# A change to a kernel

A Trainium2 kernel in raw Bass. Each change is traced through the code before it is run; then its result is given, and at the end why.

## The inputs

From the reference program:

~~~python
D_MODEL = 1024
BATCH = 1
SEQ = 1024
DEPTH = 1
DEC_BATCH = 8
DEC_SEQ = 1
PAST_LEN = 4096
PAGE_SIZE = 128
N_HEADS = 8
HEAD_DIM = 64
ATT_DIM = N_HEADS * HEAD_DIM
CONV_DIM = D_MODEL - ATT_DIM
CONV_GROUPS = 8
CONV_WIDTH = 3
Q_BLOCK = 128
EPS = 1e-6
SB_BIAS_INIT = -8.0
PROJ_WIDTHS = (CONV_DIM, CONV_DIM, CONV_DIM, CONV_DIM, ATT_DIM, ATT_DIM, ATT_DIM, ATT_DIM)
PROJ_DIM = 4 * CONV_DIM + 4 * ATT_DIM
kernel_name = "hymba_shortconv_stickbreaking_decode_step"
_drawn_inputs = setup_inputs
def setup_inputs(seed: int = 0) -> dict:
    key = jax.random.key(seed)
    ks = jax.random.split(key, 20)
    n_pages = PAST_LEN // PAGE_SIZE
    n_used = DEC_BATCH * n_pages
    n_pool = n_used + max(1, n_used // 4)
    f32 = jnp.float32
    D = D_MODEL
    page_table = jax.random.permutation(ks[0], n_pool)[:n_used].reshape(DEC_BATCH, n_pages).astype(jnp.int32)
    return {
        "x_prompt": jax.random.normal(ks[1], (BATCH, SEQ, D), f32),
        "x_sample": jax.random.normal(ks[2], (DEC_BATCH, DEC_SEQ, D), f32),
        "c_prompt": jax.random.normal(ks[3], (BATCH, D), f32),
        "c_sample": jax.random.normal(ks[4], (DEC_BATCH, D), f32),
        "cache_k": jax.random.normal(ks[5], (DEPTH, n_pool, PAGE_SIZE, N_HEADS, HEAD_DIM), f32),
        "cache_v": jax.random.normal(ks[6], (DEPTH, n_pool, PAGE_SIZE, N_HEADS, HEAD_DIM), f32),
        "state_conv": jax.random.normal(ks[7], (DEPTH, DEC_BATCH, CONV_WIDTH - 1, CONV_DIM), f32),
        "page_table": page_table,
        "w_ada": jax.random.normal(ks[8], (DEPTH, D, 3 * D), f32) * (0.5 * D ** -0.5),
        "b_ada": jax.random.normal(ks[9], (DEPTH, 3 * D), f32) * 0.02,
        "g_pre": 1.0 + 0.01 * jax.random.normal(ks[10], (DEPTH, D), f32),
        "w_in": jax.random.normal(ks[11], (DEPTH, D, PROJ_DIM), f32) * D ** -0.5,
        "conv_w": jax.random.normal(ks[12], (DEPTH, CONV_WIDTH, CONV_DIM), f32) * CONV_WIDTH ** -0.5,
        "g_conv": 1.0 + 0.01 * jax.random.normal(ks[13], (DEPTH, CONV_DIM), f32),
        "b_sb": SB_BIAS_INIT + 0.1 * jax.random.normal(ks[17], (DEPTH, N_HEADS), f32),
        "g_attn": 1.0 + 0.01 * jax.random.normal(ks[14], (DEPTH, ATT_DIM), f32),
        "w_out": jax.random.normal(ks[15], (DEPTH, CONV_DIM + ATT_DIM, D), f32) * (CONV_DIM + ATT_DIM) ** -0.5,
        "g_post": 1.0 + 0.01 * jax.random.normal(ks[16], (DEPTH, D), f32),
    }
def setup_inputs(seed=0):
    import zlib
    import numpy as np
    out = dict(_drawn_inputs(seed))
    spreads = {}
    factors = {'g_pre': 4.568, 'g_conv': 8.0, 'b_sb': 7.991, 'g_attn': 8.0, 'g_post': 8.0}
    for name, (base, spread) in spreads.items():
        noise = np.random.default_rng([zlib.crc32(name.encode()), seed]).standard_normal(out[name].shape)
        drawn = base * np.exp(spread * noise) if base else spread * noise
        out[name] = __import__('jax').numpy.asarray(drawn.astype(out[name].dtype))
    for name, factor in factors.items():
        out[name] = (out[name] * factor).astype(out[name].dtype)
    return out
~~~

## The kernel

This version passes the check below. Parts that the changes do not touch are left out, as marked.

~~~python
# ... lines 1 to 4 stand in the diff
BF16 = mybir.dt.bfloat16
F32R = mybir.dt.float32r
I32 = mybir.dt.int32
ALU = mybir.AluOpType
ACT = mybir.ActivationFunctionType
AX_X = mybir.AxisListType.X
P = 128
D = 1024
KT = D // P
SEQ = 1024
TT = SEQ // P
NB = 8
NT = SEQ + NB
NTP = SEQ + 32
CH = NT // 3
HALF = 512
GROUPS = HALF // P
# ... lines 22 to 24 left out
PAGES = 32
NPAIR = PAGES // 2
NQUAD = PAGES // 4
# ... lines 28 to 34 stand in the diff
LAST_PV = 10
SAMPLE_AT = OUT_UNITS - 3
POOL_CONSTS = 9
# ... lines 38 to 41 left out
Q_, K_, V_, GC_, GA_, HC_, CC_, BC_ = range(8)
PART = [4, 5, 6, 3, 7, 0, 2, 1]
# ... lines 44 to 53 left out
R_BA, R_GP, R_CW, R_GC, R_GA, NPAR = 0, 16, 24, 36, 40, 44
# ... lines 55 to 57 left out
SC = HB // 2
# ... lines 59 to 71 left out
SUMMED = {1: 0, 3: 1, 5: 2, 8: 3}
SUMMED_FIRST = {6: 2, 8: 3}
# ... lines 74 to 85 left out
def pieces_at(u):
    i = u // 2
    step, chunk = ("open", "mid")[i] if i < 2 else i % 3, 2 + i // 3
# ... lines 89 to 91 left out
        if slot in slots:
            return parity, slots.index(slot)
    return 0, None
def stick_breaking_mixer(nc, x_prompt, x_sample, c_prompt, c_sample, cache_k, cache_v, state_conv,
# ... lines 96 to 99 left out
    with ctx:
# ... lines 101 to 105 left out
        hT = sb("hT", [P, KT, NTP])
        xT4 = sb("xT4", [P, 4 * 4 * HB])
        ring = sb("ring", [P, 8192])
        wsl = sb("wsl", [P, 4, KT, P])
        wS = sb("wS", [P, 3, HALF])
        stage = sb("stage", [P, 2, SC])
        qT = sb("qT", [P, SEQ])
        kT = sb("kT", [P, NT])
        vN = sb("vN", [P, TT, P])
# ... lines 115 to 121 left out
        oT = sb("oT", [P, SEQ])
# ... lines 123 to 130 left out
        qb = sb("qb", [P, 2, HALF])
# ... lines 132 to 142 left out
        ident = sb("ident", [P, P])
        e32 = sb("e32", [P, 32])
# ... lines 145 to 151 left out
        par = sb("par", [P, NPAR])
        bsb = sb("bsb", [P, NH])
        rows = sb("rows", [64, D])
        stT = sb("stT", [P, GROUPS, NB, 2])
        mods = sb("mods", [P, 2 * KT, 9])
        ss = sb("ss", [P, 32])
        rs = sb("rs", [P, 32])
        half = sb("half", [P, 16])
# ... lines 160 to 166 stand in the diff
        yT = xy
        T1, T2, T3, T4 = [xT4[:, 4 * HB * i:4 * HB * (i + 1)].rearrange("p (k c) -> p k c", k=4) for i in range(4)]
        S1, S2, S4 = [wS[:, i, :].rearrange("p (k c) -> p k c", k=4) for i in range(3)]
        p5, u2 = stage[:, 0, :], stage[:, 1, :]
        qsP = wS[:, 0, :]
        gp = gab[:, 0:D]
        gp_end = wS[:, 1:3, :].rearrange("p a c -> p (a c)")
        vT = av[:, :, :].rearrange("p a c -> p (a c)")
        kN = oT[:, :].rearrange("p (t c) -> p t c", t=TT)
        gps = rows[0:NB, :]
        kS, vS = rows[32:32 + NB, 0:HALF], rows[32:32 + NB, HALF:D]
        pages = rows[NB:NB + 1, 0:NB * PAGES].bitcast(I32)
        q_rows = nc.dram_tensor("q_rows", (NB, HALF), F32, kind="Internal").ap()
        gp_row = nc.dram_tensor("gp_row", (1, D), F32, kind="Internal").ap()
        y_parts = nc.dram_tensor("y_parts", (2, GROUPS - 1, P, SEQ), F32, kind="Internal").ap()
# ... lines 182 to 187 stand in the diff
            return BX if k == 0 else Z if g < GROUPS - 1 else BY
        BANK = {1: BX, 2: BX, 5: BV, 3: BV, 6: BY, 7: BY, 4: BY}
        c_in = sem("c_in"); small_in = sem("small_in"); gate_in = sem("gate_in")
        x_in = [sem(f"x_in{i}") for i in range(2)]
        ada_full = [sem(f"ada_full{i}") for i in range(3)]
        w_full = [sem(f"w_full{i}") for i in range(4)]
# ... lines 194 to 198 left out
        par_full = sem("par_full"); par_copied = sem("par_copied")
        ssq = sem("ssq"); var_ready = sem("var_ready"); rstd_ready = sem("rstd_ready")
        x_scaled = sem("x_scaled"); xT_full = sem("xT_full")
        xT_act = sem("xT_act"); xT_dve = sem("xT_dve"); xT_sdve = sem("xT_sdve")
        ada_ps = sem("ada_ps"); ada_copied = sem("ada_copied")
        mod_ps = sem("mod_ps"); h_ready = sem("h_ready")
        qs_ps = sem("qs_ps"); qs_copied = sem("qs_copied")
        gate_ps = sem("gate_ps"); gate_step = sem("gate_step")
        step_dve = sem("step_dve")
        pj_full = sem("pj_full"); pj_free = sem("pj_free")
        qk_full = sem("qk_full"); qk_free = sem("qk_free")
# ... lines 210 to 217 left out
        q_out = sem("q_out"); q_full = [sem(f"q_full{k}") for k in range(2)]
# ... lines 219 to 233 left out
        wo_full = [sem(f"wo_full{k}") for k in range(KT)]; xr_full = [sem(f"xr_full{i}") for i in range(4)]
# ... lines 235 to 243 left out
        xs = bcb[0:NB, 0:D]
# ... lines 245 to 272 left out
        def ada_cols(lo, n):
            return adaA[:, lo:lo + n] if lo < 2048 else adaB[:, lo - 2048:lo - 2048 + n]
        w_v = w_in.rearrange("a (k p) (s g c) -> s g p (a k) c", p=P, s=8, g=GROUPS)
# ... lines 276 to 281 left out
        def _(sp_e):
            def bcast(ap, n):
                return ap.to_broadcast([P, n])
            ada_v = w_ada.rearrange("a (k p) (n c) -> n p (a k) c", p=P, c=HALF)
            x_v = x_prompt.rearrange("b (h t p) d -> h p (b t) d", p=P, h=2)
            ADA_FREE = {3: 2, 4: 1, 5: 4, 7: 5}
            def load_ada(n, src):
# ... lines 289 to 306 stand in the diff
            sp_e.dma_start(bb, bcast(b_ada[:, 2048:3072], D)).then_inc(gate_in, 16)
            load_ada(5, ada_v[4])
            sp_e.wait_ge(small_in, 16 * N_SMALL)
            sp_e.wait_ge(qs_ps, 1)
# ... lines 311 to 315 left out
            def load_pair(dst, cache, numbers, full):
                for j in range(2):
                    src = cache[0][bass.ds(numbers[1 - j], 1)].rearrange("a p h d -> (a p) (h d)")
                    sp_e.dma_start(dst[:, j, :], src).then_inc(full, 16)
# ... lines 320 to 325 left out
            def load_q(g, k):
                sp_e.dma_start(qb[:, k, :], q_rows[bass.ds(2 * g + k, 1), :].to_broadcast([P, HALF])).then_inc(q_full[k], 16)
# ... lines 328 to 337 left out
            def body(g, first, last):
                if not first:
                    sp_e.wait_ge(prod_ready, 32 * g - 16)
                    load_q(g, 0)
                for t in range(SLOTS):
                    for p in pairs_at(t):
                        numbers = pair_numbers(2 * g + p // 16, 2 * (p % 16))
                        if not (first and p < 4):
# ... lines 346 to 356 stand in the diff
                        load_q(g, 1)
                    if first and t == 18:
                        sp_e.wait_ge(ada_ps, 6)
# ... lines 360 to 364 left out
                    if not first and t == 6:
                        for b, src in enumerate((gcb, gab)):
# ... lines 367 to 372 left out
                    if t == 10:
                        sp_e.wait_ge(pj_free, PJ * g + 2)
                        sp_e.dma_start(v_prompt.rearrange("a b (t p) (g h) d -> g (a b) p t (h d)", p=P, g=GROUPS)[
                            bass.ds(g, 1)].rearrange("a b p t c -> (a b p) t c"), vN[:, :, :]).then_inc(vout, 16)
# ... lines 377 to 411 left out
            sp_e.dma_start(gp_end, gp_row.to_broadcast([P, D])).then_inc(gp_in, 16)
# ... lines 413 to 430 left out
            for t in range(TT):
# ... lines 432 to 436 left out
                else:
                    sp_e.dma_start(y_v[t][:, 0:HALF], yo(t)[:, 0:HALF]).then_inc(y_out[t % 2], 16)
                    sp_e.wait_ge(y_ready, TT + 1)
                    sp_e.dma_start(y_v[t][:, HALF:D], yo(t)[:, HALF:D]).then_inc(y_out[t % 2], 16)
                if t + 4 <= TT:
                    load_residual(t + 4)
                if t == TT - 2:
# ... lines 444 to 447 left out
                    sp_e.dma_start(conv_prompt[0, 0], qb[0:2, 0, :]).then_inc(out_done, 16)
# ... lines 449 to 454 left out
        def _(pool):
            pool.memset(ident[:, :], 0.0).then_inc(pool_const, 1)
            pool.memset(tri, -1.0).then_inc(pool_const, 1)
            pool.memset(half[:, :], -0.5).then_inc(pool_const, 1)
# ... lines 459 to 461 left out
            pool.affine_select(out=ident[:, :], in_=ident[:, :], compare_op=ALU.not_equal, fill=1.0, base=0,
                               pattern=[[-1, P]], channel_multiplier=1).then_inc(pool_const, 1)
            pool.affine_select(out=tri, in_=tri, compare_op=ALU.is_ge, fill=0.0, base=0,
                               pattern=[[-1, P]], channel_multiplier=1).then_inc(pool_const, 1)
            pool.affine_select(out=unseen[:, :], in_=unseen[:, :], compare_op=ALU.is_ge, fill=0.0, base=0,
# ... lines 467 to 474 stand in the diff
                if not (first and k == 0):
                    pool.wait_ge(d_a, 2 * g + k)
                pool.tensor_tensor(zb[:, :].rearrange("p (h r) -> p h r", h=NH), zd[:, k],
                                   bsb[:, :].unsqueeze(2).to_broadcast([P, NH, PAGES]), ALU.add).then_inc(d_zb, 1)
# ... lines 479 to 490 left out
            def weight_sum(g, pair, step):
# ... lines 492 to 495 left out
                if step == 0:
                    pool.wait_ge(w_full[b], 16 * (2 * g + 1 + pair // 2))
                    pool.wait_ge(q_out, 16)
# ... lines 499 to 501 left out
                if step == 1:
                    pool.wait_ge(w_full[a], 16 * (2 * g + 1 + pair // 2))
# ... lines 504 to 514 left out
            def body(g, first, last):
                for t in range(SLOTS):
# ... lines 517 to 520 left out
                    for p in pairs_at(t):
                        if p % 16 == 0:
                            pool.wait_ge(q_full[p // 16], 16 * g + 16)
# ... lines 524 to 526 left out
                        pool.tensor_tensor(
                            prod[:, p % 2].rearrange("p (j c) -> p j c", j=2), kring[:, p % 4],
                            qb[:, p // 16].unsqueeze(1).to_broadcast([P, 2, HALF]), ALU.mult).then_inc(prod_ready, 1)
# ... lines 530 to 551 left out
            pool.tensor_tensor(rs[:, 0:16], ss[:, 0:16], half[:, 0:16], ALU.pow).then_inc(ss_rstd, 1)
            for t in range(TT):
                if t == TT - 2:
                    pool.wait_ge(ss_var, 2)
                    pool.tensor_tensor(rs[0:NB, 16:18], ss[0:NB, 16:18], half[0:NB, 0:2], ALU.pow).then_inc(ss_rstd, 1)
                if t == TT - 1:
                    pool.wait_ge(s_var, 1)
                    pool.tensor_tensor(rs[0:NB, 22:23], ss[0:NB, 22:23], half[0:NB, 0:1], ALU.pow).then_inc(s_rstd, 1)
                pool.wait_ge(m_var, t + 1)
                pool.tensor_tensor(rs[:, 20 + t % 2:21 + t % 2], ss[:, 20 + t % 2:21 + t % 2],
                                   half[:, 0:1], ALU.pow).then_inc(m_rstd, 1)
        @block.scalar
        def _(act):
            def run(out, in_, func, done, **kw):
                nc.scalar.activation(out, in_, func, **kw).then_inc(done, 1)
            act.preload_act_table_set(ACT_SET)
            act.dma_start(xs, x_sample.rearrange("b l d -> (b l) d")).then_inc(small_in, 16)
# ... lines 569 to 587 left out
            act.dma_start(bsb[:, :], b_sb.to_broadcast([P, NH])).then_inc(small_in, 16)
            act.dma_start(pages[:, :], page_table.rearrange("(a b) n -> a (b n)", a=1)).then_inc(small_in, 16)
            for t in range(TT):
                if t % 4 == 0:
                    act.wait_ge(x_in[t // 4], 16)
                if t >= 2:
                    act.wait_ge(ssq, t - 1)
                run((tmp if t % 2 else hcb)[:, 0:D], xy[:, t, :], ACT.Square, ssq, accum_out=ss[:, t:t + 1])
            act.wait_ge(ssq, TT)
            act.wait_ge(small_in, 16 * N_SMALL)
# ... lines 598 to 616 stand in the diff
            def load_w(g, part, slot):
                act.dma_start(wsl[:, slot, :, :], w_v[PART[part]][bass.ds(g, 1)].rearrange("a p k c -> (a p) k c"))\
                    .then_inc(w_full[slot], 16)
            def evac_qk(g, m):
                act.wait_ge(qk_full, m + 1)
                if m == 0:
                    load_w(g, V_, 2)
                    load_w(g, BC_, 3)
                if m == 2:
# ... lines 626 to 632 stand in the diff
                else:
                    run(kT[:, CH * (m - 3):CH * (m - 2)], src[:, 0:CH], ACT.Copy, qk_free)
            def value_rows_copy(g, first, c):
# ... lines 636 to 638 left out
                run(vN[:, 4 * c:4 * (c + 1), :], ps[:, Z + 2, :].rearrange("p (t c) -> p t c", t=4), ACT.Copy, pj_free)
            def evac_st(g, i, j):
                n, pair, c0 = CHUNKS * g - 2 + i, i // 2, SC * (i % 2)
                first, last = g == 0, g == GROUPS - 1
                src = ps[:, BANK[j], 0:SC]
# ... lines 644 to 725 left out
            def sample_columns(g):
                act.wait_ge(bconv_ready, g + 1)
                part = lambda dst: dst[:, bass.ds(g, 1), :].rearrange("p a s -> p (a s)")
# ... lines 729 to 754 left out
            def body(g, first, last):
                for t in range(SLOTS + 1):
                    u = t - 8
                    if 0 <= u < NU:
# ... lines 759 to 762 left out
                        run(rise[:, u % 2, lo:QC], ps[:, Z + u % 3, 0:QC - lo], ACT.Relu, rise_ready,
                            bias=bsh[:, bass.ds(2 * g + head, 1)])
# ... lines 765 to 846 left out
        def _(v):
            links = [0]
            def link(ins, base=None):
                links[0] += 1
                ins.then_inc(step_dve, 1)
                v.wait_ge(step_dve, links[0] if base is None else base + links[0])
# ... lines 853 to 855 left out
            v.memset(hT[:, :, SEQ:NTP], 0.0).then_inc(dve_const, 1)
# ... lines 857 to 866 left out
            v.tensor_reduce(own[:, :], ident[:, :].rearrange("p (a i) -> p i a", i=NH), AX_X, ALU.add)\
                .then_inc(dve_const, 1)
            v.wait_ge(dve_const, 12)
            v.tensor_reduce(pick[:, :], e32[:, :].rearrange("p (q h) -> p q h", q=BATCH), AX_X, ALU.add)\
# ... lines 871 to 873 left out
            v.scalar_tensor_tensor(cwk, cnat, 0.0, cwk, ALU.min, ALU.subtract).then_inc(c_w, 1)
            v.wait_ge(c_act, 4)
# ... lines 876 to 914 stand in the diff
                cols = slice(HALF * n, HALF * (n + 1))
                gs = 3 * n
# ... lines 917 to 919 left out
                v.tensor_tensor(gps[:, cols], ps[0:NB, DB, :], bb[0:NB, cols], ALU.add).then_inc(gate_step, 1)
                v.wait_ge(gate_step, gs + 1)
                v.tensor_tensor(gps[:, cols], gps[:, cols], gp[0:NB, cols], ALU.mult).then_inc(gate_step, 1)
                v.wait_ge(gate_step, gs + 2)
                v.wait_ge(gate_ps, 2 * n + 2)
                v.tensor_tensor(bb[:, cols], ps[:, OB, :], bb[:, cols], ALU.add).then_inc(gate_step, 1)
                v.wait_ge(gate_step, gs + 3)
                v.tensor_tensor(gp[:, cols], gp[:, cols], bb[:, cols], ALU.mult).then_inc(gp_done, 1)
                if n == 1:
                    v.memset(ssa[:, :], 0.0).then_inc(gate_step, 1)
                    v.wait_ge(gate_step, 7)
# ... lines 931 to 937 stand in the diff
                v.tensor_tensor(T2, b22, T1, ALU.subtract).then_inc(t_sum, 1)
                v.wait_ge(t_sum, 3)
                v.tensor_tensor(T4, b21, T2, ALU.subtract).then_inc(t_sum, 1)
            def value_weight_sum(g, step):
                n = PAIRS * g
                a11, a12 = wsl[:, 2, 0:4, :], wsl[:, 2, 4:8, :]
                a21, a22 = wsl[:, 3, 0:4, :], wsl[:, 3, 4:8, :]
                if step == 0:
                    v.wait_ge(w_full[3], 16 * (2 * g + 1))
                    v.wait_ge(q_out, 16)
# ... lines 948 to 950 left out
                if step == 1:
                    v.wait_ge(w_full[2], 16 * (2 * g + 1))
# ... lines 953 to 963 left out
            def product_sum(g, first, i, j):
                n, pair, c1 = CHUNKS * g - 2 + i, i // 2, HB + SC * (i % 2)
                src = ps[:, BANK[j], 0:SC]
# ... lines 967 to 971 left out
                if j == 3:
# ... lines 973 to 977 left out
                    else:
                        v.tensor_tensor((vT, gcb, hcb)[pair - 1][:, c1:c1 + SC], src, u2, ALU.add).then_inc(d_c12, 1)
                else:
                    v.wait_ge(e_p5, n + 1)
                    off = c1 + (2 if pair == 3 else 0)
                    v.tensor_tensor((kT, bcb, gab, ub)[pair][:, off:off + SC], src, p5, ALU.add).then_inc(d_c22, 1)
            def body(g, first, last):
# ... lines 985 to 988 left out
                def decode_log_weights(k):
                    v.wait_ge(ms_full, MS * g + (M_CUM1 if k else M_CUM0) + 1)
                    v.wait_ge(d_sp, 2 * g + k + 1)
                    bank = cumulate_bank(g, k)
# ... lines 993 to 997 left out
                    v.tensor_tensor(zb[:, :], ps[:, bank, 0:256], zb[:, :], ALU.add).then_inc(ms_free, 1)
                for t in range(SLOTS):
# ... lines 1000 to 1006 left out
                    chunk = (SUMMED_FIRST if first else SUMMED).get(t)
                    if u > 0 and u % 6 == 0:
                        chunk = 3 + u // 6
# ... lines 1010 to 1109 left out
            def out_copy(g):
                v.wait_ge(pv_done, NU * (g + 1))
                v.wait_ge(o_free, g + 1)
                v.tensor_copy(oT[:, QC:2 * QC], ps[:, OB, :]).then_inc(ob_ready, 1)
# ... lines 1114 to 1122 left out
            v.tensor_scalar(ss[:, 0:16], ps[:, MB, 0:16], 1.0 / HALF, EPS, ALU.mult, ALU.add).then_inc(ss_var, 1)
            def decode_rows():
# ... lines 1125 to 1138 left out
                v.tensor_tensor(blk(6), blk(4), samp[:, 2], ALU.mult).then_inc(e_ysT, 1)
                v.tensor_tensor(blk(7), blk(5), samp[:, 3], ALU.mult).then_inc(e_ysT, 1)
                v.wait_ge(conv_ps, 1)
                lk(v.tensor_copy(om[0:NB, :], ps[0:NB, DB, :]))
                v.tensor_copy(qb[0:2, 0, :], ps[0:2, MB, :]).then_inc(conv_sb, 1)
# ... lines 1144 to 1147 left out
            def sample_mix():
# ... lines 1149 to 1151 left out
                v.scalar_tensor_tensor(sA, sB, rs[0:NB, 17:18], sA, ALU.mult, ALU.add).then_inc(s_mix, 1)
            def sample_var():
                v.wait_ge(s_sq, 1)
                v.tensor_scalar(ss[0:NB, 22:23], ss[0:NB, 28:29], EPS, None, ALU.add).then_inc(s_var, 1)
            def sample_out():
                v.wait_ge(s_rstd, 1)
                lk(v.scalar_tensor_tensor(sA, sA, rs[0:NB, 22:23], gps, ALU.mult, ALU.mult))
                v.wait_ge(xr_full[TT % 4], 16 * (TT // 4 + 1))
                v.tensor_tensor(sA, sA, residual_of(TT)[0:NB, :], ALU.add).then_inc(ys_ready, 1)
            v.wait_ge(ss_rstd, 1)
            for n in range(OUT_UNITS):
# ... lines 1163 to 1175 left out
                v.scalar_tensor_tensor(mm_(t)[:, half_cols], ps[:, 2 * (n % 3) + 1, :], rs[:, 8 + t:9 + t],
                                       ma(t)[:, half_cols], ALU.mult, ALU.add).then_inc(m_ready, 1)
# ... lines 1178 to 1192 left out
                for cols in ([slice(0, D)] if t < TT - 1 else [slice(0, HALF), slice(HALF, D)]):
# ... lines 1194 to 1196 left out
                    v.tensor_tensor(yo(t)[:, cols], yo(t)[:, cols], residual[:, cols], ALU.add).then_inc(y_ready, 1)
        @block.tensor
        def _(pe):
            def mm(out, l, r, start, stop):
                return nc.tensor.matmul(out, l, r, start=start, stop=stop, skip_group_check=True)
            pe.wait_ge(pool_const, POOL_CONSTS)
            pe.wait_ge(c_silu, 1)
            for k in range(KT):
                last = nc.tensor.transpose(ps[:, MB, 9 * k:9 * k + 9], cwk[:, P * k:P * (k + 1)], ident[0:9, 0:9])
            last.then_inc(cT_full, 1)
            pe.wait_ge(small_in, 16 * N_SMALL)
            nc.tensor.transpose(ps[:, DB, 0:NPAR], parN, ident[0:NPAR, 0:NPAR])
            for g in range(GROUPS):
                last = nc.tensor.transpose(ps[:, DB, 64 + 16 * g:80 + 16 * g], stN[:, g, :], ident[0:16, 0:16])
            last.then_inc(par_full, 1)
            pe.wait_ge(dve_const, 13)
# ... lines 1213 to 1253 stand in the diff
                else:
                    pe.wait_ge(qs_copied, 2)
                strips(DB, lambda k: cT[:, k, :], 5 + 2 * n).then_inc(ada_ps, 1)
            def gate_sums(n):
                pe.wait_ge(ada_copied, 5 + n)
# ... lines 1259 to 1277 stand in the diff
                        if not first:
                            pe.wait_ge(a_ready, NU * g)
                    else:
                        pe.wait_ge(d_c12, CHUNKS * g + 2)
                        pe.wait_ge(pj_free, PJ * g + 1)
                    for j in range(4):
                        t = 4 * c + j
                        last = nc.tensor.transpose(ps[:, Z + 2, P * j:P * (j + 1)], vT[:, P * t:P * (t + 1)], ident[:, :])
                    last.then_inc(pj_full, 1)
# ... lines 1287 to 1295 stand in the diff
                    if k == 0:
                        pe.wait_ge(e_c11, CHUNKS * g + 3)
                    elif last_:
                        pe.wait_ge(e_c21, CHUNKS * g + 6)
                    bank = cumulate_bank(g, k)
                    mm(ps[:, bank, 0:256], ntri[:, :].bitcast(F32), spd[:, :], True, True)
                    mm(ps[:, bank, 256:512], nones[:, 0:1].to_broadcast([P, P]), spd[:, :], True, True).then_inc(ms_full, 1)
# ... lines 1303 to 1307 left out
                def scores(u):
                    t, b0, nb, _ = UNITS[u]
                    if u == 0 and first:
                        pe.wait_ge(qk_free, 6)
# ... lines 1312 to 1334 left out
                def outputs(u):
# ... lines 1336 to 1342 left out
                    cols = slice(P * (t % 4), P * (t % 4 + 1))
# ... lines 1344 to 1350 left out
                def key_rows(n):
# ... lines 1352 to 1358 left out
                    if n < 2:
                        for j in range(4):
                            last = nc.tensor.transpose(ps[:, OB, P * j:P * (j + 1)],
                                                       kT[:, P * (4 * n + j):P * (4 * n + j + 1)], ident[:, :])
                    else:
                        pe.wait_ge(d_c12, CHUNKS * g + 2)
                        nc.tensor.transpose(ps[0:NB, OB, 0:P], kT[:, SEQ:NT], ident[:, :])
# ... lines 1366 to 1376 stand in the diff
                        if first and t == 6 and at == 0:
                            gate_sums(1)
                    if t == 7:
# ... lines 1380 to 1389 stand in the diff
                    if u < NU and u % 2 == 0:
                        scores(u)
# ... lines 1392 to 1396 left out
                    if u < NU:
                        for i, j, ks in pieces_at(u)[0]:
                            product(g, i, j, ks)
# ... lines 1400 to 1423 left out
            def product(g, i, j, ks=range(4)):
# ... lines 1425 to 1428 left out
                if ks[0] == 0:
                    if j == 1:
                        if s == 0:
                            pe.wait_ge(w_full[a], 16 * (2 * g + 1 + pair // 2))
                        if opens:
                            pe.wait_ge(qk_free, 5)
# ... lines 1435 to 1438 left out
                    if j == 5:
                        if opens:
                            pe.wait_ge(qk_free, 6)
# ... lines 1442 to 1562 left out
def kernel(**inputs):
# ... lines 1564 to 1570 left out
    for name in _INS:
        a = _np.ascontiguousarray(inputs[name])
        arrays[f"in_{name}_dram"] = a
        args.append(nc.dram_tensor(f"in_{name}_dram", a.shape, _mybir.dt.from_np(a.dtype), kind="ExternalInput").ap())
    for i, shape in enumerate(_OUTS):
        args.append(nc.dram_tensor(f"out_{i}_dram", shape, _mybir.dt.float32, kind="ExternalOutput").ap())
# ... lines 1577 to 1579 left out
~~~

## The check

Each version is built for the chip and then run in the instruction-level simulator with its race detector on. The run must end, and the outputs must be finite and agree with the reference within bounds. A version can fail by a data race, a semaphore race, a deadlock, NaN or inf, wrong values, a read of memory that it has not written, or a refusal by the build. The simulator fills memory that was never written with NaN and refuses most reads of bytes that still belong to an earlier tile.

## Change 1, to the kernel above

~~~diff
--- before.py
+++ after.py
@@ -1,4 +1,5 @@
 from contextlib import ExitStack
+import itertools
 import concourse.bass as bass
 from concourse import mybir
 F32 = mybir.dt.float32
@@ -28,7 +29,7 @@
 EPS = 1e-6
 CLAMP = 40.0
 HIDE = -2.0 ** 100
-ADA_AT = (8, 16)
+SLAB = (0, 2, 1, 3)
 OUT_UNITS = 2 * TT
 WO_ORDER = [0, 4, 1, 5, 2, 6, 3, 7]
 LAST_QUADS = (1, 3, 5, 7, 8, 9)
@@ -160,7 +161,11 @@
         kring = ring[:, 0:4096].rearrange("p (s j c) -> p s j c", s=4, j=2)
         vring = ring[:, 4096:8192].rearrange("p (s j c) -> p s j c", s=4, j=2)
         ada_slot = [ring[:, 4096 * i:4096 * (i + 1)].rearrange("p (k c) -> p k c", k=KT) for i in range(2)]
-        ada_slot.append(wsl[:, :, :, :].rearrange("p s k c -> p (s k c)").rearrange("p (k c) -> p k c", k=KT))
+        slab_tiles = [qT[:, :], kT[:, 0:SEQ], vN[:, :, :].rearrange("p t c -> p (t c)"), oT[:, :]]
+        def ada_rows(slot, k):
+            if slot < 2:
+                return ada_slot[slot][:, k, :]
+            return slab_tiles[k // 2][:, HALF * (k % 2):HALF * (k % 2 + 1)]
         def ada_at(n):
             return {0: (0, 1), 1: (1, 1), 2: (2, 1), 3: (1, 2), 4: (0, 2), 5: (1, 3), 7: (1, 4)}[n]
         xy = xT4[:, 0:TT * D].rearrange("p (t d) -> p t d", t=TT)
@@ -182,6 +187,7 @@
         ps = ctx.enter_context(nc.psum_tensor("ps", [P, 8, HALF], F32))
         Z, OB, PJB, DB, MB = 0, 3, 4, 6, 7
         BX, BV, BY = PJB, PJB + 1, MB
+        QK_BANK = (Z, Z + 1, Z + 2, PJB, PJB + 1, MB)
         def pool_sums(g, pair):
             return 3 * g - 1 + (pair if pair == 0 else pair - 1)
         def cumulate_bank(g, k):
@@ -289,18 +295,22 @@
                 if n in ADA_FREE:
                     sp_e.wait_ge(ada_ps, ADA_FREE[n])
                 slot = ada_at(n)[0]
-                sp_e.dma_start(ada_slot[slot], src).then_inc(ada_full[slot], 16)
+                if slot < 2:
+                    sp_e.dma_start(ada_slot[slot], src).then_inc(ada_full[slot], 16)
+                else:
+                    for i, tile in enumerate(slab_tiles):
+                        sp_e.dma_start(tile.rearrange("p (k c) -> p k c", k=2), src[:, 2 * i:2 * i + 2, :])\
+                            .then_inc(ada_full[slot], 16)
             sp_e.dma_start(cnat[0:1, :], c_prompt).then_inc(c_in, 16)
             sp_e.dma_start(cnat[1:9, :], c_sample).then_inc(c_in, 16)
             sp_e.dma_start(xy[:, 0:4, :], x_v[0]).then_inc(x_in[0], 16)
             sp_e.dma_start(xy[:, 4:8, :], x_v[1]).then_inc(x_in[1], 16)
-            load_ada(0, ada_v[0])
-            load_ada(1, ada_v[1])
-            load_ada(2, ada_v[2])
-            load_ada(3, ada_v[3])
-            sp_e.wait_ge(ada_ps, 3)
-            for s in range(2):
-                sp_e.dma_start(wsl[:, s, :, :], w_v[PART[s]][0]).then_inc(w_full[s], 16)
+            load_ada(0, ada_v[SLAB[0]])
+            load_ada(1, ada_v[SLAB[1]])
+            sp_e.dma_start(wsl[:, 0, :, :], w_v[PART[0]][0]).then_inc(w_full[0], 16)
+            load_ada(2, ada_v[SLAB[2]])
+            load_ada(3, ada_v[SLAB[3]])
+            sp_e.dma_start(wsl[:, 1, :, :], w_v[PART[1]][0]).then_inc(w_full[1], 16)
             load_ada(4, w_in[0, :, 2048:2560].rearrange("(k p) c -> p k c", p=P))
             sp_e.dma_start(conv_sample[0, :, 0, :], state_conv[0, :, 1, :]).then_inc(out_done, 16)
             sp_e.dma_start(gp, bcast(g_post, D)).then_inc(gate_in, 16)
@@ -346,11 +356,6 @@
                             sp_e.wait_ge(prod_ready, 32 * g + p - 3)
                         load_pair(kring[:, p % 4], cache_k, numbers, k_full[p % 4])
                     if first and t == 1:
-                        sp_e.wait_ge(qs_copied, 2)
-                        sp_e.dma_start(q_rows, qsP[0:NB, :]).then_inc(q_out, 16)
-                        sp_e.wait_ge(q_out, 16)
-                        load_q(g, 0)
-                        load_q(g, 1)
                         load_ada(7, ada_v[5])
                     if not first and t == 3:
                         sp_e.wait_ge(prod_ready, 32 * g)
@@ -467,8 +472,10 @@
                                pattern=[[-1, P]], channel_multiplier=1).then_inc(pool_const, 1)
             pool.affine_select(out=ident_b[:, :], in_=ident_b[:, :], compare_op=ALU.not_equal, fill=1.0, base=0,
                                pattern=[[-1, P]], channel_multiplier=1).then_inc(pool_const, 1)
-            pool.wait_ge(var_ready, 2)
-            pool.tensor_tensor(rs[:, 0:TT], ss[:, 0:TT], half[:, 0:TT], ALU.pow).then_inc(rstd_ready, 1)
+            pool.wait_ge(var_ready, 1)
+            pool.tensor_tensor(rs[:, 0:4], ss[:, 0:4], half[:, 0:4], ALU.pow).then_inc(rstd_ready, 1)
+            pool.wait_ge(var_ready, 3)
+            pool.tensor_tensor(rs[:, 4:TT], ss[:, 4:TT], half[:, 4:TT], ALU.pow).then_inc(rstd_ready, 1)
             pool.tensor_tensor(rs[0:NB, TT:TT + 1], ss[0:NB, TT:TT + 1], half[0:NB, 0:1], ALU.pow).then_inc(rstd_ready, 1)
             def decode_scores(g, k, first):
                 pool.wait_ge(red_done, 32 * g + 16 * (k + 1))
@@ -598,19 +605,23 @@
             run(tmp[0:NB, 0:D], xs, ACT.Square, ssq, accum_out=ss[0:NB, TT:TT + 1])
             def ada_copy(n):
                 act.wait_ge(ada_ps, n + 1)
-                run(ada_cols(HALF * n, HALF), ps[:, PJB + n % 2, :], ACT.Copy, ada_copied)
+                run(ada_cols(HALF * SLAB[n], HALF), ps[:, PJB + n % 2, :], ACT.Copy, ada_copied)
             for n in range(2):
                 ada_copy(n)
-            for n in range(0, 2 * KT, 2):
-                if n in ADA_AT:
-                    ada_copy(2 + ADA_AT.index(n))
-                act.wait_ge(xT_full, n + 1)
-                run(hT[:, n // 2, 0:HALF], ps[:, n % 4, :], ACT.Copy, xT_act)
+            for k in range(KT):
+                act.wait_ge(xT_full, KT + k + 1)
+                run(hT[:, k, HALF:SEQ], ps[:, k % 4, :], ACT.Copy, xT_act)
+            ada_copy(2)
             ada_copy(3)
             act.wait_ge(qs_ps, 1)
             run(qsP, ps[:, DB, :], ACT.Copy, qs_copied, scale=HD ** -0.5)
             act.wait_ge(qs_ps, 2)
             run(qsP[0:NB, :], ps[0:NB, DB, :], ACT.Copy, qs_copied)
+            act.wait_ge(qs_copied, 2)
+            act.dma_start(q_rows, qsP[0:NB, :]).then_inc(q_out, 16)
+            act.wait_ge(q_out, 16)
+            for k in range(2):
+                act.dma_start(qb[:, k, :], q_rows[k:k + 1, :].to_broadcast([P, HALF])).then_inc(q_full[k], 16)
             def gate_strips(n):
                 act.wait_ge(ada_ps, 5 + n)
                 run(ada_cols(HALF * (4 + n), HALF), ps[:, DB, :], ACT.Copy, ada_copied)
@@ -626,7 +637,7 @@
                     load_w(g, GC_, 0)
                 if m == 5:
                     load_w(g, GA_, 1)
-                src = ps[:, PJB + m % 2, :]
+                src = ps[:, QK_BANK[m], :]
                 if m < 3:
                     n = CH if m < 2 else SEQ - 2 * CH
                     run(qT[:, CH * m:CH * m + n], src[:, 0:n], ACT.Copy, qk_free, scale=HD ** -0.5)
@@ -876,39 +887,61 @@
             v.tensor_tensor(cwk, cnat, cwk, ALU.mult).then_inc(c_silu, 1)
             v.wait_ge(cT_full, 1)
             v.tensor_copy(cT[:, :, 0:9], ps[:, MB, 0:9 * KT].rearrange("p (k c) -> p k c", k=KT)).then_inc(cT_copied, 1)
+            def row_scales(t0):
+                for t in range(t0, t0 + 4):
+                    v.tensor_scalar(xy[:, t, :], xy[:, t, :], rs[:, t:t + 1], None, ALU.mult).then_inc(x_scaled, 1)
+            v.wait_ge(ssq, 4)
+            v.tensor_scalar(ss[:, 0:4], ss[:, 0:4], 1.0 / D, EPS, ALU.mult, ALU.add).then_inc(var_ready, 1)
+            v.wait_ge(rstd_ready, 1)
+            row_scales(0)
             v.wait_ge(par_full, 1)
             v.tensor_copy(par[:, :], ps[:, DB, 0:NPAR]).then_inc(par_copied, 1)
             v.tensor_copy(stT[:, :, :, :], ps[:, DB, 64:64 + 64].rearrange("p (g b w) -> p g b w", g=GROUPS, b=NB))\
                 .then_inc(par_copied, 1)
+            for k in range(KT):
+                v.wait_ge(xT_full, k + 1)
+                v.tensor_copy(hT[:, k, 0:HALF], ps[:, k % 4, :]).then_inc(xT_dve, 1)
             v.wait_ge(ssq, TT + 1)
-            v.tensor_scalar(ss[:, 0:TT], ss[:, 0:TT], 1.0 / D, EPS, ALU.mult, ALU.add).then_inc(var_ready, 1)
+            v.tensor_scalar(ss[:, 4:TT], ss[:, 4:TT], 1.0 / D, EPS, ALU.mult, ALU.add).then_inc(var_ready, 1)
             v.tensor_scalar(ss[0:NB, TT:TT + 1], ss[0:NB, TT:TT + 1], 1.0 / D, EPS, ALU.mult, ALU.add)\
                 .then_inc(var_ready, 1)
-            v.wait_ge(rstd_ready, 2)
-            for t in range(TT):
-                v.tensor_scalar(xy[:, t, :], xy[:, t, :], rs[:, t:t + 1], None, ALU.mult).then_inc(x_scaled, 1)
+            v.wait_ge(rstd_ready, 3)
+            row_scales(4)
             v.tensor_scalar(xs, xs, rs[0:NB, TT:TT + 1], None, ALU.mult).then_inc(x_scaled, 1)
-            for n in range(1, 2 * KT, 2):
-                v.wait_ge(xT_full, n + 1)
-                v.tensor_copy(hT[:, n // 2, HALF:SEQ], ps[:, n % 4, :]).then_inc(xT_dve, 1)
-            v.wait_ge(xT_full, 2 * KT + 1)
-            v.tensor_copy(hT[:, :, SEQ:NT], ps[:, MB, 128:128 + NB * KT].rearrange("p (k b) -> p k b", k=KT))\
-                .then_inc(xT_sdve, 1)
-            v.wait_ge(mod_ps, 1)
             mps = ps[:, MB, 256:256 + 9 * 2 * KT].rearrange("p (k c) -> p k c", c=9)
-            link(v.tensor_tensor(mods[:, :, :], mps, par[:, R_BA:R_BA + 16].unsqueeze(2).to_broadcast([P, 16, 9]), ALU.add))
-            link(v.tensor_scalar(mods[:, KT:, :], mods[:, KT:, :], 1.0, None, ALU.add))
-            link(v.tensor_tensor(mods[:, KT:, :], mods[:, KT:, :],
-                                 par[:, R_GP:R_GP + 8].unsqueeze(2).to_broadcast([P, KT, 9]), ALU.mult))
-            v.wait_ge(xT_act, KT)
-            v.wait_ge(xT_sdve, 1)
-            link(v.tensor_tensor(hT[:, :, SEQ:NT], hT[:, :, SEQ:NT], mods[:, KT:, 1:9], ALU.mult))
-            v.tensor_tensor(hT[:, :, SEQ:NT], hT[:, :, SEQ:NT], mods[:, 0:KT, 1:9], ALU.add).then_inc(h_ready, 1)
-            for c in range(3):
+            def modulation(a):
+                v.wait_ge(mod_ps, a + 1)
+                sh, sc = slice(4 * a, 4 * a + 4), slice(KT + 4 * a, KT + 4 * a + 4)
+                bias = lambda at: par[:, R_BA + at.start:R_BA + at.stop].unsqueeze(2).to_broadcast([P, 4, 9])
+                link(v.tensor_tensor(mods[:, sc, :], mps[:, sc, :], bias(sc), ALU.add))
+                link(v.tensor_scalar(mods[:, sc, :], mods[:, sc, :], 1.0, None, ALU.add))
+                v.tensor_tensor(mods[:, sh, :], mps[:, sh, :], bias(sh), ALU.add)
+                link(v.tensor_tensor(mods[:, sc, :], mods[:, sc, :],
+                                     par[:, R_GP + 4 * a:R_GP + 4 * a + 4].unsqueeze(2).to_broadcast([P, 4, 9]), ALU.mult))
+            def modulate_samples(a):
+                ks, cols = slice(4 * a, 4 * a + 4), slice(SEQ, NT)
+                link(v.tensor_tensor(hT[:, ks, cols], hT[:, ks, cols], mods[:, KT + 4 * a:KT + 4 * a + 4, 1:9], ALU.mult))
+                v.tensor_tensor(hT[:, ks, cols], hT[:, ks, cols], mods[:, ks, 1:9], ALU.add).then_inc(h_ready, 1)
+            def modulate(a, c):
                 cols = slice(CH * c, min(CH * (c + 1), SEQ))
-                for k in range(KT):
+                for k in range(4 * a, 4 * a + 4):
                     v.tensor_scalar(hT[:, k, cols], hT[:, k, cols], mods[:, KT + k, 0:1], mods[:, k, 0:1],
                                     ALU.mult, ALU.add).then_inc(h_ready, 1)
+            modulation(0)
+            v.wait_ge(xT_dve, KT)
+            modulate(0, 0)
+            v.wait_ge(xT_full, 2 * KT + 1)
+            v.tensor_copy(hT[:, :, SEQ:NT], ps[:, DB, 128:128 + NB * KT].rearrange("p (k b) -> p k b", k=KT))\
+                .then_inc(xT_sdve, 1)
+            v.wait_ge(xT_sdve, 1)
+            modulate_samples(0)
+            v.wait_ge(xT_act, KT)
+            modulate(0, 1)
+            modulate(0, 2)
+            modulation(1)
+            modulate_samples(1)
+            for c in range(3):
+                modulate(1, c)
             link(v.tensor_scalar(bsh[:, :], bsb[:, :], -CLAMP, None, ALU.add))
             PRO = links[0]
             def gates(n):
@@ -931,7 +964,7 @@
             def channel_sums():
                 b11, b12 = hT[:, 0:4, 0:HB], hT[:, 0:4, HB:NT]
                 b21, b22 = hT[:, 4:8, 0:HB], hT[:, 4:8, HB:NT]
-                v.wait_ge(h_ready, 1 + 3 * KT)
+                v.wait_ge(h_ready, 2 + 3 * KT)
                 v.tensor_tensor(T1, b12, b11, ALU.subtract).then_inc(t_sum, 1)
                 v.tensor_tensor(T3, b22, b12, ALU.subtract).then_inc(t_sum, 1)
                 v.wait_ge(t_sum, 2)
@@ -1213,41 +1246,15 @@
             pe.wait_ge(cT_copied, 1)
             def strips(bank, lhs, n):
                 slot, fill = ada_at(n)
-                pe.wait_ge(ada_full[slot], 16 * fill)
+                pe.wait_ge(ada_full[slot], 16 * fill if slot < 2 else 64)
                 for k in range(KT):
                     j = k % 4
-                    last = mm(ps[32 * j:32 * j + 32, bank, :], lhs(k), ada_slot[slot][:, k, :], k < 4, k >= 4)
+                    last = mm(ps[32 * j:32 * j + 32, bank, :], lhs(k), ada_rows(slot, k), k < 4, k >= 4)
                 return last
             def ada(n):
                 if n >= 2:
                     pe.wait_ge(ada_copied, n - 1)
                 strips(PJB + n % 2, lambda k: cT[:, k, :], n).then_inc(ada_ps, 1)
-            ada(0)
-            ada(1)
-            pe.wait_ge(x_scaled, TT + 1)
-            for n in range(2 * KT):
-                if n in ADA_AT:
-                    ada(2 + ADA_AT.index(n))
-                if n >= 4:
-                    pe.wait_ge(xT_dve if n % 2 else xT_act, (n - 4) // 2 + 1)
-                for j in range(4):
-                    last = nc.tensor.transpose(ps[:, n % 4, P * j:P * (j + 1)],
-                                               xy[:, 4 * (n % 2) + j, P * (n // 2):P * (n // 2 + 1)], ident[:, :])
-                last.then_inc(xT_full, 1)
-            ada(3)
-            for k in range(KT):
-                last = nc.tensor.transpose(ps[:, MB, P + NB * k:P + NB * (k + 1)], xs[:, P * k:P * (k + 1)],
-                                           ident[0:NB, 0:NB])
-            last.then_inc(xT_full, 1)
-            pe.wait_ge(ada_copied, 4)
-            pe.wait_ge(xT_sdve, 1)
-            for k in range(2 * KT):
-                last = mm(ps[:, MB, 256 + 9 * k:265 + 9 * k], ada_cols(P * k, P), e32[:, 0:9], True, True)
-            last.then_inc(mod_ps, 1)
-            pe.wait_ge(h_ready, 1)
-            pe.wait_ge(par_copied, 2)
-            strips(DB, lambda k: hT[:, k, SEQ:NTP], 4).then_inc(qs_ps, 1)
-            pe.wait_ge(ada_copied, 4)
             def gate_strips(n):
                 if n:
                     pe.wait_ge(gate_step, 3)
@@ -1259,19 +1266,74 @@
                 mm(ps[0:NB, DB, :], e32[:, 1:9], ada_cols(2048 + HALF * n, HALF), True, True).then_inc(gate_ps, 1)
                 mm(ps[:, OB, :], e32[:, 0:1].to_broadcast([P, P]), ada_cols(2048 + HALF * n, HALF), True, True)\
                     .then_inc(gate_ps, 1)
+            def turn_rows(m):
+                h, k = divmod(m, KT)
+                if m >= 4:
+                    pe.wait_ge(xT_act if m >= 4 + KT else xT_dve, (m - 4) % KT + 1)
+                for j in range(4):
+                    last = nc.tensor.transpose(ps[:, k % 4, P * j:P * (j + 1)], xy[:, 4 * h + j, P * k:P * (k + 1)],
+                                               ident[:, :])
+                last.then_inc(xT_full, 1)
+            def mod_sums(a):
+                pe.wait_ge(ada_copied, 2 * a + 2)
+                for k in itertools.chain(range(4 * a, 4 * a + 4), range(KT + 4 * a, KT + 4 * a + 4)):
+                    last = mm(ps[:, MB, 256 + 9 * k:265 + 9 * k], ada_cols(P * k, P), e32[:, 0:9], True, True)
+                last.then_inc(mod_ps, 1)
+            def project_qk(m, a):
+                part, chunk = divmod(m, 3)
+                if part == Q_:
+                    pe.wait_ge(h_ready, (4, 9, 13, 18, 22, 26)[3 * a + chunk])
+                if chunk == 0 and a == 0:
+                    pe.wait_ge(w_full[part], 16)
+                for k in range(4 * a, 4 * a + 4):
+                    last = mm(ps[:, QK_BANK[m], 0:CH], wsl[:, part, k, :], hT[:, k, CH * chunk:CH * (chunk + 1)],
+                              k == 0, k == KT - 1)
+                if a:
+                    last.then_inc(qk_full, 1)
+            def query_rows():
+                pe.wait_ge(qs_copied, 1)
+                mm(ps[0:NB, DB, :], e32[:, 0:NB], qsP, True, True).then_inc(qs_ps, 1)
+            pe.wait_ge(x_scaled, 4)
+            for m in range(KT):
+                turn_rows(m)
+            ada(0)
+            ada(1)
+            pe.wait_ge(x_scaled, TT + 1)
+            for m in range(KT, KT + 4):
+                turn_rows(m)
+            mod_sums(0)
+            for m in range(KT + 4, 2 * KT):
+                turn_rows(m)
+            pe.wait_ge(par_copied, 2)
+            for k in range(KT):
+                last = nc.tensor.transpose(ps[:, DB, P + NB * k:P + NB * (k + 1)], xs[:, P * k:P * (k + 1)],
+                                           ident[0:NB, 0:NB])
+            last.then_inc(xT_full, 1)
+            pe.wait_ge(xT_act, 5)
+            project_qk(0, 0)
+            ada(2)
+            pe.wait_ge(xT_act, 6)
+            project_qk(1, 0)
+            ada(3)
+            pe.wait_ge(xT_act, 7)
+            project_qk(2, 0)
+            mod_sums(1)
+            pe.wait_ge(ada_copied, 4)
+            project_qk(3, 0)
+            project_qk(4, 0)
+            pe.wait_ge(h_ready, 14)
+            strips(DB, lambda k: hT[:, k, SEQ:NTP], 4).then_inc(qs_ps, 1)
+            project_qk(5, 0)
+            query_rows()
+            project_qk(0, 1)
+            gate_strips(0)
+            project_qk(1, 1)
+            project_qk(2, 1)
+            gate_sums(0)
+            for m in range(3, 6):
+                project_qk(m, 1)
+            gate_strips(1)
             def body(g, first, last_):
-                def project_qk(m):
-                    part, chunk = divmod(m, 3)
-                    if part == Q_:
-                        pe.wait_ge(h_ready, 1 + KT * (chunk + 1))
-                    if chunk == 0:
-                        pe.wait_ge(w_full[part], 16)
-                    if m >= 2:
-                        pe.wait_ge(qk_free, m - 1)
-                    for k in range(KT):
-                        last = mm(ps[:, PJB + m % 2, 0:CH], wsl[:, part, k, :], hT[:, k, CH * chunk:CH * (chunk + 1)],
-                                  k == 0, k == KT - 1)
-                    last.then_inc(qk_full, 1)
                 def value_rows(c):
                     if c == 0:
                         pe.wait_ge(e_c11, CHUNKS * g + 2)
@@ -1287,9 +1349,6 @@
                 def misc_ready(n):
                     if not (first and n == 0):
                         pe.wait_ge(ms_free, MS * g + n)
-                def query_rows():
-                    pe.wait_ge(qs_copied, 1)
-                    mm(ps[0:NB, DB, :], e32[:, 0:NB], qsP, True, True).then_inc(qs_ps, 1)
                 def cumulate(k):
                     misc_ready(M_CUM1 if k else M_CUM0)
                     pe.wait_ge(d_sp, 2 * g + k + 1)
@@ -1366,11 +1425,8 @@
                         last = nc.tensor.transpose(ps[0:NB, OB, P:2 * P], vT[:, SEQ:NT], ident[:, :])
                     last.then_inc(ms_full, 1)
                 for t in range(8):
-                    if first and t < 6:
-                        project_qk(t)
-                    if first and t == 0:
-                        query_rows()
                     if first and t == 6:
+                        pe.wait_ge(qk_free, 6)
                         mm(ps[:, BY, 0:SC], ident[:, :], hT[:, 0, 0:SC], True, True)
                     for at, code in enumerate(EARLY_FIRST.get(t, ()) if first else EARLY[t]):
                         product(g, code // 10, code % 10)
@@ -1380,10 +1436,6 @@
                         value_rows(0)
                         key_rows(0)
                         product(g, 4, 1)
-                    if first and t in (1, 5):
-                        gate_strips(t // 5)
-                    if first and t == 2:
-                        gate_sums(0)
                     page_values(t)
                 for t in range(8, SLOTS + 2):
                     u = t - 8
~~~

### Trace

Step 1, inventory.
- Header: `itertools` imported; `ADA_AT` replaced by `SLAB = (0, 2, 1, 3)`.
- Third ada slot moves from `wsl` to `qT`, `kT`, `vN`, `oT` through `ada_rows`.
- `QK_BANK` gives banks 0, 1, 2, 4, 5, 7.
- SP: slab loads become four DMAs; weight loads lose `wait_ge(ada_ps, 3)`; the `q_rows` round trip leaves SP.
- Pool: pow split in two, `rstd_ready` total 3.
- ACT: copies the second half of hT (`xT_act`), slab-ordered ada copies, the q round trip, new source banks in `evac_qk`.
- DVE: row scales in two groups, first-half copies (`xT_dve`), modulation per half of k, `h_ready` renumbered; `channel_sums` waits 26.
- PE: prologue rewritten, Q/K groups split into halves a=0 and a=1, all moved ahead of `body`; a `qk_free` 6 wait at t=6.

Step 2, slab 2. Each tile offers 1024 columns: `qT` SEQ, `kT[:, 0:SEQ]`, `vN` 8*128, `oT` SEQ. Rows k=0,1 go to tile 0 and k=6,7 to tile 3 in both the loader and `ada_rows`. Four DMAs give 64, and `16 * fill if slot < 2 else 64` asks for 64. The first ACT write of `qT` follows `qk_full` 1, posted by project_qk(0,1), later on PE than ada(2). Whether a startup tile in omitted lines 245-272 aliases these four cannot be seen.

Step 3, slots 0 and 1. Loads 0 and 4 use slot 0, with load 4 after `ada_ps` 1. Loads 1, 3, 5, 7 use slot 1, after `ada_ps` 2, 4 and 5 for the last three. PE posts ada(0..3) as 1..4 and gate_strips(0) as 5, so each refill follows its reader. `kring` shares slot 0; SP still waits `qs_ps` 1, posted by strips 4. `wsl` no longer holds ada rows, so the removed wait on 3 guarded nothing that remains.

Step 4, slab order. ada_copy(0), (1) write columns 0:512 and 1024:1536. mod_sums(0) waits `ada_copied` 2 and reads k=0..3 and 8..11, exactly those columns. mod_sums(1) waits 4 and reads 512:1024 and 1536:2048. Correct columns.

Step 5, statistics. DVE waits `ssq` 4, scales ss 0:4 and posts `var_ready` 1; Pool posts `rstd_ready` 1; four row scales give `x_scaled` 4. Squares t=0..3 have finished reading xy by then. The second part: `ssq` 9, `var_ready` 3, `rstd_ready` 3, `x_scaled` 9. PE's waits of 4 and TT+1=9 match.

Step 6, transposes in banks 0..3. turn_rows(4) waits `xT_dve` 1, m=8 waits 5, m=11 waits 8, m=12 waits `xT_act` 1, m=15 waits 4. Each is the evacuation of the bank's previous content. DVE waits `xT_full` 1..8, ACT waits 9..16, and the xs transposes post 17, which DVE awaits as 2*KT+1. project_qk(0,0) takes bank 0 after `xT_act` 5 (k=4), bank 1 after 6, bank 2 after 7.

Step 7, `h_ready`. modulate(0,0) gives 4, samples(0) 5, (0,1) 9, (0,2) 13, samples(1) 14, then 18, 22, 26. The table (4, 9, 13, 18, 22, 26) agrees, chunk 2's sample columns being done at 5 and 14. Strips 4 waits 14, the channel sums 26. modulate(0,1) crosses column 512 into ACT's copies, and `wait_ge(xT_act, KT)` stands before it.

Step 8, can the prologue deadlock? PE at project_qk(0,0) needs `h_ready` 4, hence `mod_ps` 1 and `xT_dve` 8, both from earlier PE work. `h_ready` 9 needs `xT_full` 17 and `xT_act` 8, whose transposes are already issued. ACT reaches ada_copy(2) after its eight copies, none of which needs ada(2). mod_sums(1) needs ada_copy(3), whose strips precede it. No cycle.

Step 9, are split groups broken by another start? Groups stay open in banks 0, 1, 2, 4, 5, 7. After project_qk(0,0), ada(2) and ada(3) use banks 4 and 5 before groups 3 and 4 open, and `ada_copied` 4 clears them. mod_sums(1) uses bank 7 before group 5 opens. Later prologue users are DB=6 and OB=3. The Trainium skill's PSUM page says a `first_mm` clears bits over its whole bank; none lands in an open one.

Step 10, collisions in banks 7 and 6. Group 5 writes bank 7 columns 0:344, over mps at 256. It follows `h_ready` 14, after modulation(1) has read mps. mod_sums(1) follows `h_ready` 13, after modulation(0). In DB, xs transposes follow `par_copied` 2, and strips 4 follows 14, after the `xT_sdve` copy.

Step 11, the unsignalled instruction. `v.tensor_tensor(mods[:, sh, :], mps[:, sh, :], bias(sh), ALU.add)` carries no increment. Could its write be read too early, or could its read of bank 7 meet group 5? The next DVE instruction is linked and waited on. The VectorE queue is strict FIFO, and the VectorE page of the Trainium skill says the next op does not start until the pipe empties, while warning that a direct read-after-write is unsafe unless a semaphore or an intervening op is present. Here both a later op and a wait on it stand before any reader of the shift, and `h_ready` 14 is posted later still. It holds if the checker carries in-order completion within DVE, as it must for PE's `last.then_inc`.

Step 12, q round trip. ACT waits `qs_copied` 2, writes `q_rows`, waits `q_out` 16, then loads qb rows 0 and 1, each 16 on `q_full[k]`. That is what Pool awaits at g=0. SP's next load_q waits `prod_ready`, later than Pool's wait, so increments from two queues stay ordered. query_rows posts `qs_ps` 2 before ACT rewrites `qsP[0:NB]`. SP's pair loads up to t=1 need no `prod_ready`, since load_q formerly came after them.

Step 13, Q/K evacuation. `evac_qk` reads `QK_BANK[m]` after `qk_full` m+1, and PE posts m=0..5 in order. GC_ replaces Q weights after `qk_full` 3, GA_ replaces K weights after 6. With six banks no `qk_free` wait is needed inside. Products on bank 4 wait for 5 (group 3 is free at 4), j=5 waits 6, and BY=7 is opened at t=6 behind the new `wait_ge(qk_free, 6)`.

Step 14, gates. gate_strips(0) waits `qs_copied` 2, gate_sums(0) `ada_copied` 5, gate_strips(1) `gate_step` 3. All Q/K groups ACT might evacuate first are either issued earlier or do not depend on these waits. DVE's first product sum is at t=6, so gates(0) should not need the PE body; its call site is left out.

Step 15, weighing. No printed line shows a fault. The riskiest new access is group 5 writing bank 7 over mps, closed by `pe.wait_ge(h_ready, 14)`. What remains is the unsignalled shift add and unseen aliases of the four slab tiles. The forecast is a pass.

Verdict before the run: it passes the check (chance of passing: 76 in 100).

### Result

The version passed the check. It also gave the right result on a Trainium2 chip.

## Why change 1 passed

A near version failed with a data race:

~~~text
PsumBankConflict: PSUM bank conflict (core 0): DVE READ(ps) and the earlier PE WRITE(ps) both use PSUM bank 7, partitions 0-31, and nothing orders them: the earlier instruction is PE instruction #104 and engine DVE is only synchronized with PE instructions through #85.
Prior Instruction I-12237 :  PE Matmult out=[dt.float32@ps_set+3728:[[4096, 128], [1, 8]]] in=[dt.float32@ident_set:[[128, 8], [1, 8]], dt.float32@bcb_set+256:[[1032, 8], [1, 128]]] start_tensor_calc=True stop_tensor_calc=True is_transpose=True tile_size=(32, 128) tile_position=(0, 0) 
[cut]
~~~

From that version to this one:

~~~diff
--- before.py
+++ after.py
@@ -932,5 +932,5 @@
             modulate(0, 0)
             v.wait_ge(xT_full, 2 * KT + 1)
-            v.tensor_copy(hT[:, :, SEQ:NT], ps[:, MB, 128:128 + NB * KT].rearrange("p (k b) -> p k b", k=KT))\
+            v.tensor_copy(hT[:, :, SEQ:NT], ps[:, DB, 128:128 + NB * KT].rearrange("p (k b) -> p k b", k=KT))\
                 .then_inc(xT_sdve, 1)
             v.wait_ge(xT_sdve, 1)
@@ -1305,6 +1305,7 @@
             for m in range(KT + 4, 2 * KT):
                 turn_rows(m)
+            pe.wait_ge(par_copied, 2)
             for k in range(KT):
-                last = nc.tensor.transpose(ps[:, MB, P + NB * k:P + NB * (k + 1)], xs[:, P * k:P * (k + 1)],
+                last = nc.tensor.transpose(ps[:, DB, P + NB * k:P + NB * (k + 1)], xs[:, P * k:P * (k + 1)],
                                            ident[0:NB, 0:NB])
             last.then_inc(xT_full, 1)
@@ -1322,5 +1323,4 @@
             project_qk(4, 0)
             pe.wait_ge(h_ready, 14)
-            pe.wait_ge(par_copied, 2)
             strips(DB, lambda k: hT[:, k, SEQ:NTP], 4).then_inc(qs_ps, 1)
             project_qk(5, 0)
~~~

The place where this could most easily have broken is the set of xs transposes, which PE issues after `mod_sums(0)`. `mod_sums(0)` posts `mod_ps` 1. DVE then runs `modulation(0)`, which reads `mps` in `MB`, bank 7, while PE goes on without waiting for DVE.

The near version wrote the xs transposes to `ps[:, MB, P + NB * k...]`. Its message shows this write at offset 3728 = 7*512 + 144, which is k=2. DVE was ordered with PE only through #85, likely the `mod_ps` increment, while the transpose is #104. The DVE read is cut off, but is likely `modulation(0)` reading `mps`. Disjoint columns do not help: the Trainium skill's PSUM page makes the bank and the 32-partition quadrant the unit of collision.

Here the transposes go to `DB`, bank 6. DVE's earlier reads there are the `par` and `stT` copies. They are closed by `pe.wait_ge(par_copied, 2)`, now placed before the transposes. DVE's copy out follows `xT_full` 17, and the next PE write to the bank, strips 4, follows `pe.wait_ge(h_ready, 14)`. In bank 7 the next PE write is `mod_sums(1)`. It follows the `h_ready` 13 wait in `project_qk(2, 0)`, which comes after the reads of `modulation(0)`.

The trace in hindsight. The forecast was right. Step 10 decided it: "xs transposes follow `par_copied` 2", with 13 and 14 closing bank 7. Step 15 named group 5 over `mps` as the riskiest access; the near run shows that the xs transposes beside `modulation(0)` were the place that had broken, and step 10 covers their new bank in one sentence.

Left-out lines carried the aliasing of the slab tiles in step 2, the pair loads up to t=1 in step 12, and in step 14 the call site of `gates` and "DVE's first product sum is at t=6", an inference from `SUMMED_FIRST`, since the body lines that act on it are left out. The pass settles these for the checker, along with the unsignalled shift add of step 11. The chip run gave the right result.

To carry over. When PE work is reordered so that it runs on while DVE evacuates an earlier result, list each PE write by PSUM bank and quadrant, not by column. For each, find the wait that follows DVE's last read of that bank, and when a scratch output changes bank, move the new bank's wait ahead of it.
